# A change to a kernel

A Trainium2 kernel in Tile. Each change is traced through the code before it is run; then its result is given, and at the end why.

## The inputs

From the reference program:

~~~python
D_MODEL = 1024
BATCH = 1
SEQ = 1024
DEPTH = 2
DEC_BATCH = 1
DEC_SEQ = 256
PAST_LEN = 128
HEAD_DIM = 64
A_HEADS = 4
A_VDIM = 2 * HEAD_DIM
B_HEADS = 4
C_HEADS = 4
MEM_TOKENS = 256
GRID_W = 64
NA_ROWS = 8
NA_COLS = 16
T5_BUCKETS = 32
T5_MAX_DIST = 128
Q_BLOCK = 128
D_FF = 2816
CONV_WIDTH = 3
EPS = 1e-6
A_QK = A_HEADS * HEAD_DIM
A_V = A_HEADS * A_VDIM
B_W = B_HEADS * HEAD_DIM
C_W = C_HEADS * HEAD_DIM
MIX_WIDTH = A_V + B_W + C_W
IN_SPLITS = (A_QK, A_QK, A_QK, A_QK, A_V, B_W, B_W, B_W, C_W)
IN_WIDTH = 4 * A_QK + A_V + 3 * B_W + C_W
kernel_name = 'hymba_diff_natten_mem_encoder'
_drawn_inputs = setup_inputs
def setup_inputs(seed: int = 0) -> dict:
    key = jax.random.key(seed)
    ks = jax.random.split(key, 32)
    nrm = jax.random.normal
    f32 = jnp.float32
    def gain(k, shape):
        return 1.0 + 0.02 * nrm(k, shape, f32)
    return {
        'x_prompt': nrm(ks[0], (BATCH, SEQ, D_MODEL), f32),
        'x_sample': nrm(ks[1], (DEC_BATCH, DEC_SEQ, D_MODEL), f32),
        'mem_prompt': nrm(ks[2], (BATCH, MEM_TOKENS, D_MODEL), f32),
        'mem_sample': nrm(ks[3], (DEC_BATCH, MEM_TOKENS, D_MODEL), f32),
        'norm1_g': gain(ks[4], (DEPTH, D_MODEL)),
        'w_in': nrm(ks[5], (DEPTH, D_MODEL, IN_WIDTH), f32) * D_MODEL ** -0.5,
        'qn_a': gain(ks[6], (DEPTH, HEAD_DIM)),
        'kn_a': gain(ks[7], (DEPTH, HEAD_DIM)),
        'lam_q1': 0.1 * nrm(ks[8], (DEPTH, HEAD_DIM), f32),
        'lam_k1': 0.1 * nrm(ks[9], (DEPTH, HEAD_DIM), f32),
        'lam_q2': 0.1 * nrm(ks[10], (DEPTH, HEAD_DIM), f32),
        'lam_k2': 0.1 * nrm(ks[11], (DEPTH, HEAD_DIM), f32),
        'subln_g': gain(ks[12], (DEPTH, A_VDIM)),
        'rel_bias': 0.5 * nrm(ks[13], (T5_BUCKETS, A_HEADS), f32),
        'qn_b': gain(ks[14], (DEPTH, HEAD_DIM)),
        'kn_b': gain(ks[15], (DEPTH, HEAD_DIM)),
        'na_bias': 0.5 * nrm(ks[16], (DEPTH, B_HEADS, 2 * NA_ROWS - 1, 2 * NA_COLS - 1), f32),
        'mem_g': gain(ks[17], (DEPTH, D_MODEL)),
        'w_mem_kv': nrm(ks[18], (DEPTH, D_MODEL, 2 * C_W), f32) * D_MODEL ** -0.5,
        'qn_c': gain(ks[19], (DEPTH, HEAD_DIM)),
        'kn_c': gain(ks[20], (DEPTH, HEAD_DIM)),
        'w_out': nrm(ks[21], (DEPTH, MIX_WIDTH, D_MODEL), f32) * MIX_WIDTH ** -0.5,
        'norm2_g': gain(ks[22], (DEPTH, D_MODEL)),
        'w_up': nrm(ks[23], (DEPTH, D_MODEL, 2 * D_FF), f32) * D_MODEL ** -0.5,
        'conv_w': nrm(ks[24], (DEPTH, CONV_WIDTH, 2 * D_FF), f32) * CONV_WIDTH ** -0.5,
        'conv_b': 0.01 * nrm(ks[25], (DEPTH, 2 * D_FF), f32),
        'w_down': nrm(ks[26], (DEPTH, D_FF, D_MODEL), f32) * D_FF ** -0.5,
    }
def setup_inputs(seed=0):
    import zlib
    import numpy as np
    out = dict(_drawn_inputs(seed))
    spreads = {}
    factors = {'qn_a': 4.185,
     'kn_a': 4.14,
     'lam_q1': 2.99,
     'subln_g': 3.866,
     'qn_b': 8.0,
     'kn_b': 8.0,
     'mem_g': 8.0,
     'qn_c': 8.0,
     'kn_c': 8.0,
     'norm2_g': 3.002,
     'conv_b': 5.872}
    for name, (base, spread) in spreads.items():
        noise = np.random.default_rng([zlib.crc32(name.encode()), seed]).standard_normal(out[name].shape)
        drawn = base * np.exp(spread * noise) if base else spread * noise
        out[name] = __import__('jax').numpy.asarray(drawn.astype(out[name].dtype))
    for name, factor in factors.items():
        out[name] = (out[name] * factor).astype(out[name].dtype)
    return out
~~~

## The kernel

This version passes the check below. Parts that the changes do not touch are left out, as marked.

~~~python
import itertools
import math
from contextlib import ExitStack
import numpy as np
import concourse.bass as bass
import concourse.tile as tile
from concourse import mybir
from concourse._compat import with_exitstack
F32 = mybir.dt.float32
F32R = mybir.dt.float32r
I32 = mybir.dt.int32
AF = mybir.ActivationFunctionType
# ... lines 13 to 18 left out
KD = 8
NFF = 22
# ... lines 21 to 26 left out
G_FF = 28
G_MEM = G_FF + 3 * NFF
NG = G_MEM + 4
V_N1, V_N2, V_NM, V_QK, V_SUB, V_CONV = 0, 16, 32, 48, 60, 62
# ... lines 31 to 33 left out
CH = ((256, 4, 0, 0), (512, 2, 0, 2), (512, 2, 512, 6))
# ... lines 35 to 56 left out
):
# ... lines 58 to 63 left out
    pool = ctx.enter_context(tc.tile_pool(name="slots", bufs=NSLOT))
# ... lines 65 to 67 left out
    pp1 = ctx.enter_context(tc.tile_pool(name="pp1", bufs=4, space=PSUM))
    dram = ctx.enter_context(tc.tile_pool(name="scratch", bufs=1, space=DRAM))
    def slot(shape=(1024,), dt=F32, n="s"):
# ... lines 71 to 78 left out
        return pp1.tile([128, *shape], F32, tag="p1", name=nm(n))
# ... lines 80 to 121 left out
    for l in range(L):
# ... lines 123 to 127 left out
        order += [(l, G_FF), (l, G_FF + 1)]
        for j in range(1, NFF + 1):
            up = [(l, G_FF + 3 * j + i) for i in range(2)] if j < NFF else []
            if j == NFF - 1:
                up.reverse()
            order += up[:1] + [(l, G_FF + 3 * j - 1)] + up[1:]
# ... lines 134 to 151 left out
    def w_ahead(n_split, n_load):
        while ws["sp"] < min(ws["gt"] + n_split, len(order)):
            w_split()
        while ws["ld"] < min(ws["sp"] + n_load, len(order)):
            w_load()
    def w_get(l, g, n_split=1, n_load=2):
        i = ws["gt"]
        assert order[i] == (l, g), (order[i], l, g)
        while ws["sp"] <= i:
            w_split()
        ws["gt"] += 1
        w_ahead(n_split, n_load)
        return hls.pop(i)
# ... lines 165 to 176 left out
    def norm_sq(acc, t, i):
        s = slot(t.shape[1:], n="sq")
        act(out=flat(s), in_=flat(t), func=AF.Square)
        def half(x):
            a = x.shape[1] // 2
            dve.tensor_tensor(out=x[:, 0:a], in0=x[:, 0:a], in1=x[:, a:2 * a], op=OP.add)
            return x[:, 0:a]
        def add():
            x = s
            if t.shape[1] == 4 or i == 3:
                x = half(s)
            if not acc:
                acc.append(x)
            else:
                (pol if now else dve).tensor_tensor(out=acc[0], in0=acc[0], in1=x, op=OP.add)
                if t.shape[1] == 4 or i == 2:
                    acc[0] = half(acc[0])
        now = i == 1 and t.shape[1] == 2
        if now:
            add()
        return (lambda: None) if now else add
    def norm_a(xt):
        acc = []
        for i, t in enumerate(xt):
            norm_sq(acc, t, i)()
        return acc
    def norm_root(acc, T, r=None):
        nt = T // 128
        ps = P1(n="pn")
        x = acc[0][:, 0]
# ... lines 207 to 219 left out
    def norm_parts(xt, st, T, g0, hs, ls, every=4):
        rs = []
        def tile(i):
            def f():
                t = xt[i]
# ... lines 225 to 233 left out
                hs.append(h)
                ls.append(lo)
            return f
        return [lambda: rs.append(norm_spread(st(), T))] + [tile(i) for i in range(len(xt))]
    def norm_stat(acc, T, rs):
        nt = T // 128
        st = norm_root(acc, T, rs)
# ... lines 241 to 248 left out
    def gain_tile(t, i, g0, hs, ls, beside=False):
        a = t.shape[1]
        h, lo = slot(t.shape[1:], F32R, n="hh"), slot(t.shape[1:], F32R, n="hl")
        g = [vcol(g0 + a * i + j) for j in range(a)]
        if beside:
            y = slot(t.shape[1:], n="xg")
            for j in range(a):
                act(out=y[:, j], in_=t[:, j], func=AF.Copy, scale=g[j])
            copy(flat(h), flat(y))
            pol.tensor_tensor(out=flat(lo), in0=flat(y), in1=f32(flat(h)), op=OP.subtract)
        else:
            for j in range(a):
                act(out=h[:, j], in_=t[:, j], func=AF.Copy, scale=g[j])
            for j in range(a):
                dve.scalar_tensor_tensor(out=lo[:, j], in0=t[:, j], scalar=g[j], in1=f32(h[:, j]),
                                         op0=OP.mult, op1=OP.subtract)
        hs.append(h)
        ls.append(lo)
    def gain_split(xt, g0):
        hs, ls = [], []
        for i, t in enumerate(xt):
            gain_tile(t, i, g0, hs, ls)
# ... lines 271 to 325 left out
    def lambdas():
# ... lines 327 to 331 left out
        dve.tensor_reduce(out=e[:, 0:4], in_=pr.rearrange("p a b c -> p (a b) c"), op=OP.add, axis=AX.X)
# ... lines 333 to 377 left out
    def mem_norm(l):
# ... lines 379 to 383 left out
        def sq():
            d["acc"] = norm_a(d["mt"])
        def stat():
            d["spread"] = norm_stat(d["acc"], 512, rsx[:, l, 10:14])
# ... lines 388 to 390 left out
    def mem_products(l, due):
# ... lines 392 to 394 left out
        for i in range(2):
            wh, wl = w_view(w_get(l, G_MEM + i, 2, 2), 8)
# ... lines 397 to 400 left out
            sq.append(qk_square(ps, 512))
        g = [w_view(w_get(l, G_MEM + 2 + i, 2, 2), 4) for i in range(2)]
# ... lines 403 to 434 left out
    def load_x(src, c):
        T, a, _, i0 = CH[c]
        ts = []
        for i in range(KD // a):
            t = slot((a, T), n="x")
            dma(out=flat(t), in_=src[i0 + i])
            ts.append(t)
# ... lines 442 to 445 left out
    def v_units(l, u, g, H, c):
# ... lines 447 to 450 left out
        def unit(tp):
            ps = []
            def f():
                ps.append(P1((2, 256), n="pv"))
                for t in range(2):
                    for k in range(KD):
                        wh, wl = g[k // 4]
                        t1 = 128 * (2 * tp + t)
                        ah, al = fk(H[0], c, k)[:, t1:t1 + 128], fk(H[1], c, k)[:, t1:t1 + 128]
# ... lines 460 to 462 left out
            def e():
                if not vt:
                    vt.append(slot((4, 256), n="vt"))
# ... lines 466 to 473 left out
    def v_get(l, u):
        return [w_view(w_get(l, 2 * u + i, 0 if u != 1 else 1, 1), 4) for i in range(2)]
    def v_begin(l, H):
        g = v_get(l, 2)
        units = v_units(l, 2, g, H, 0)
        units[0][0]()
        early[l] = (g, units)
    def projections(l, H, er, hook):
# ... lines 482 to 484 left out
        def due(at, f):
            later.append((at, next(count), f))
# ... lines 487 to 497 left out
        for c in range(3):
            for i, u in enumerate(us):
                if len(g) == i:
                    g.append(v_get(l, u))
                hook("v", 2 * c + i)
                units = v_units(l, u, g[i], H, c) if c or i or not begun else begun[1]
# ... lines 504 to 517 left out
        for i, (name, p, kind) in enumerate(COLS):
# ... lines 519 to 523 left out
            wh, wl = w_view(w_get(l, G_COL + i, 2 if i == 13 else 1, 2), 8)
            z = slot(n="z")
            grp["z"].append(z)
            for c in (1, 0, 2):
                T, _, t0, _ = CH[c]
                ps = P1(n="pc")
                for k in range(KD):
                    mm3(ps[:, :T], wh[:, k], wl[:, k], fk(H[0], c, k), fk(H[1], c, k), k == 0, k == KD - 1)
# ... lines 532 to 571 left out
        for c in range(3):
            hook("v", 8 + c)
            for k, (f, e) in enumerate(v_units(l, 1, g, H, c)):
# ... lines 575 to 592 left out
    def pipe(steps, filler):
        ticks = {}
        for t, st in enumerate(steps):
            for place, lag, f in st:
                ticks.setdefault(t + lag, []).append((place, t, f))
# ... lines 598 to 609 left out
    def softmax4(st, src, p):
        dve.tensor_reduce(out=st[:, 0:4], in_=src, op=OP.min, axis=AX.X)
        for i in range(4):
            expo(p[:, i], src[:, i], st[:, i:i + 1], st[:, 4 + i:5 + i])
    def panel_step(qk, bias, v_ap, osb):
        d = {}
        def s0():
# ... lines 617 to 628 left out
            dve.tensor_reduce(out=st[:, 0:4], in_=src, op=OP.min, axis=AX.X)
# ... lines 630 to 652 left out
    def c_steps(l, osb, S):
# ... lines 654 to 687 left out
        for p in range(2):
# ... lines 689 to 691 left out
            for qb in range(0, 8, 2):
# ... lines 693 to 695 left out
                st.append(panel_step(qk, None, v_ap(0), lambda p=p, qb=qb: osb[6 + p][0][:, qb:qb + 2, :]))
# ... lines 697 to 699 left out
            st.append(panel_step(qk, None, v_ap(1), lambda p=p: osb[6 + p][1]))
            out.append((prep(p), st))
        return out
    def b_step(i, p, osb, S):
# ... lines 704 to 711 left out
        def s0():
# ... lines 713 to 715 left out
            for hd in range(2):
# ... lines 717 to 728 left out
                d["p"].append(s)
# ... lines 730 to 733 left out
        def s1():
            d["at"] = []
            for hd in range(2):
# ... lines 737 to 746 left out
                d["at"].append(at)
            if nkt == 5:
                for hd in range(2):
                    dve.tensor_copy(d["at"][hd][0:64, 4], p5[0:64, hd])
# ... lines 751 to 762 left out
    def b_steps(l, osb, S):
        def prep(p):
            r = {}
            cp = dve.tensor_copy if p else copy
            def load(hd, i):
                def f():
# ... lines 769 to 778 left out
                    if i == 0:
# ... lines 780 to 784 left out
                        S["bt", p].append((bt, bi))
# ... lines 786 to 788 left out
            def split(hd, i):
                def f():
                    t = r.pop((hd, i))
                    if i == 0:
# ... lines 793 to 795 left out
                        S["bs", p].append(sp)
# ... lines 797 to 803 left out
        for p in range(2):
# ... lines 805 to 812 left out
            out.append((prep(p), st))
        return out
    def a_step(l, h, qb, osb, S):
# ... lines 816 to 818 left out
        def half(c):
            st = d["st"]
            H = S["a", h]
            q, (kh, kl) = H["q"][c], H["k"][c]
# ... lines 823 to 826 left out
            d["p"].append(p)
            m, bl = st[:, c:c + 1], st[:, 2 + c:3 + c]
            ml, mr = st[:, 4 + c:5 + c], st[:, 6 + c:7 + c]
            if hi < 1024:
                dve.tensor_reduce(out=mr, in_=ps[:, hi:], op=OP.min, axis=AX.X)
            if lo:
                dve.tensor_reduce(out=ml, in_=ps[:, :lo], op=OP.min, axis=AX.X)
# ... lines 834 to 872 left out
    def a_sample(l, h, osb, S):
        d = {}
        def s0():
            st = stats()
            H = S["a", h]
            sp, kl, tb = H["sp"], H["skl"], S["tb"][h // 2][:, h % 2]
# ... lines 879 to 916 left out
    def a_prep(l, h, osb, S):
        p, r0 = h // 2, 64 * (h % 2)
        H = S["a", h] = {"q": [None, None], "k": [None, None]}
        r = {}
        cp = copy if h else dve.tensor_copy
        def load_s():
# ... lines 923 to 935 left out
            H["vs"] = vs
        def split_s():
# ... lines 938 to 942 left out
            H.update(sp=sp, skl=kl)
        def load(n):
            def f():
                if n == "q1":
                    H["va"] = slot((8, 128), n="va")
                    dma(out=H["va"], in_=vd[l][p][2:10, :, 128 * (h % 2):128 * (h % 2) + 128].rearrange("t p n -> p t n"))
# ... lines 949 to 951 left out
        def split(n):
            def f():
# ... lines 954 to 956 left out
                H[n[0]][int(n[1]) - 1] = x[0] if n[0] == "q" else x
# ... lines 958 to 995 left out
    def out_pieces(l, stage, MIX, X, src):
# ... lines 997 to 999 left out
        def piece(gi, c, m0, nm_):
            T, a, _, i0 = CH[c]
            def f():
                if gi not in hold:
                    hold[gi] = [x.rearrange("p (m k n) -> p m k n", m=nmc, k=len(ks)) for x in w_get(l, G_OUT + g0 + gi, 1, 1)]
# ... lines 1005 to 1012 left out
                if X[c][m // a] is None:
                    X[c][m // a] = slot((a, T), n="x")
                    dma(out=flat(X[c][m // a]), in_=src[i0 + m // a])
                x = X[c][m // a][:, m % a:m % a + nm_]
# ... lines 1017 to 1024 left out
                if stage < 2 and (m + nm_) % a == 0:
                    xt, i = X[c][m // a], i0 + m // a
                    X[c][m // a] = None
                    stores.append(lambda: dma(out=xd[i], in_=flat(xt)))
# ... lines 1029 to 1031 left out
        for gi in range(n):
            for c in range(3):
                for m0 in range(0, nmc, 2 if c == 0 else 1):
                    pieces.append((gi, c, piece(gi, c, m0, 2 if c == 0 else 1)))
        return pieces
    def ff_up(H, w):
        wh, wl = w_view(w, 8)
        z = {}
        def piece(c, k0, k1):
            def f():
# ... lines 1042 to 1049 left out
                for k in range(k0, k1):
                    mm3(o, wh[:, k], wl[:, k], fk(H[0], c, k), fk(H[1], c, k), k == 0, k == KD - 1)
# ... lines 1052 to 1056 left out
    def ff_conv(l, t, z, a, s):
        w0, w1, w2, b = [vcol(V_CONV + (l * 44 + t) * 4 + i) for i in range(4)]
        out = []
        for acc, c, n in ((a, 1, 1024), (s, 0, 256)):
            def src(c=c):
                return z[0][:, :256] if c == 0 else flat(z[1])
            def f(acc=acc, n=n, src=src):
                act(out=acc, in_=src(), func=AF.Identity, scale=w1, bias=b)
                dve.scalar_tensor_tensor(out=acc[:, 1:n], in0=src()[:, 0:n - 1], scalar=w0, in1=acc[:, 1:n],
                                         op0=OP.mult, op1=OP.add)
            def g(acc=acc, n=n, src=src):
                dve.scalar_tensor_tensor(out=acc[:, 0:n - 1], in0=src()[:, 1:n], scalar=w2, in1=acc[:, 0:n - 1],
# ... lines 1069 to 1071 left out
    def ff_act(av, sv, ag, sg, au, silu=False):
        out = []
        for a, g, n in ((av, ag, 1024), (sv, sg, 256)):
# ... lines 1075 to 1082 left out
            out.append(f)
# ... lines 1084 to 1104 left out
    def ff_down(X, *parts):
        out = []
        for c in range(3):
            T, a, t0, _ = CH[c]
            def step(c, m0, n, T=T, a=a, t0=t0):
                def f():
# ... lines 1111 to 1117 left out
                    x = X[c][m0 // a][:, m0 % a:m0 % a + n]
# ... lines 1119 to 1123 left out
    def layer(l, H, er, hook, tail):
        S = {"tb": [None, None]}
# ... lines 1126 to 1143 left out
        projections(l, H, er, hk)
        mark(nc, f"att{l}")
        MIX = [[[None] * (KD // CH[c][1]) for c in range(3)] for _ in range(2)]
        X = [[None] * (KD // CH[c][1]) for c in range(3)]
# ... lines 1148 to 1150 left out
        for h in range(4):
            steps.append(a_sample(l, h, osb, S))
            steps += [a_step(l, h, qb, osb, S) for qb in range(8)]
        at = {}
        def on(t, f):
            at.setdefault(t, []).append(f)
# ... lines 1157 to 1171 left out
        add(t_a + 3, lambda: [(2600, f) for _, _, f in out_pieces(l, 0, MIX, X, xin if l == 0 else xd)])
# ... lines 1173 to 1186 left out
        add(ta[2] + 6, lambda: [(1300, f) for _, _, f in out_pieces(l, 1, MIX, X, xd)])
        last = {}
        def drop():
# ... lines 1190 to 1194 left out
            last["p"] = out_pieces(l, 2, MIX, X, xd)
# ... lines 1196 to 1219 left out
        def nb(c):
            H2[0][c], H2[1][c] = [], []
            return norm_parts(X[c], lambda: st[c], CH[c][0], V_N2 + 8 * l, H2[0][c], H2[1][c], 4)
        def nr(c):
            st[c] = norm_root(st[c], CH[c][0])
        w_ahead(2, 1)
        for c in (1, 2):
            for i in range(len(X[c])):
                X[c][i] = slot((CH[c][1], CH[c][0]), n="x")
                dma(out=flat(X[c][i]), in_=xd[CH[c][3] + i])
        roots(2, 6, 10)()
        scale((2, 2), (3, 2), eng=None)()
        fin = [f for _, f in done((2, 2), (3, 2))]
        n1, n2, n0 = nb(1), nb(2), nb(0)
        at = {5: fin[:1], 6: fin[1:], 10: [lambda: nr(1)], 13: n1[:2], 14: n1[2:3],
              15: [lambda: w_ahead(2, 1)] + n1[3:4], 17: n1[4:]}
        i = 0
        adds = []
        for c in (1, 2, 0):
            mine = [f for _, cc, f in pcs if cc == c]
            st[c] = []
            per = len(mine) // len(X[c])
            for k, f in enumerate(mine):
                f()
                while adds:
                    adds.pop()()
                if k % per == per - 1:
                    adds.append(norm_sq(st[c], X[c][k // per], k // per))
                for g in at.get(i, ()):
                    g()
                i += 1
        MIX = None
        mark(nc, f"ffn{l}")
        pend = []
        def flush(k=1):
            for _ in range(k):
                if pend:
                    pend.pop(0)()
        au_prev, dn = None, []
        for j in range(NFF):
            t0 = G_FF + 3 * j
            end = j == NFF - 1
            av, sv = slot(n="av"), small()
            if end:
                break
            pv, zv = ff_up(H2, w_get(l, t0, 1, 1))
            if j == 0:
                pg, zg = ff_up(H2, w_get(l, t0 + 1, 1, 1))
                cv = ff_conv(l, j, zv, av, sv)
                for f in pv[:1] + [lambda: nr(2)] + pv[1:2] + adds + pv[2:4] + pg[:1] + n2[:3] + \
                        pg[1:2] + [lambda: nr(0)] + n2[3:4] + pg[2:3] + n2[4:] + pg[3:4]:
                    f()
                for f in pv[4:5] + n0 + pv[5:8] + cv[:2] + pg[4:8] + pv[8:] + cv[2:] + pg[8:]:
                    f()
            else:
                for i, f in enumerate(pv):
                    f()
                    flush(1)
                cv = ff_conv(l, j, zv, av, sv)
                pend += cv
                wd = w_get(l, G_FF + 3 * (j - 1) + 2, 1, 1)
                dn = ff_down(X, (wd, au_prev))
                pg, zg = ff_up(H2, w_get(l, t0 + 1, 1, 1))
                for i, f in enumerate(pg):
                    f()
                    flush(1)
                    for _ in range(2):
                        if dn:
                            dn.pop(0)()
            ag, sg = slot(n="ag"), small()
            au_prev = {}
            pend += ff_conv(l, 22 + j, zg, ag, sg) + ff_act(av, sv, ag, sg, au_prev)
        pg, zg = ff_up(H2, w_get(l, t0 + 1, 1, 1))
        for f in pg[8:] + pg[:8]:
            f()
            flush(1)
        ag, sg = slot(n="ag"), small()
        cv = ff_conv(l, 22 + j, zg, ag, sg)
        pend += cv[2:] + [lambda: act(out=sg, in_=sg, func=AF.Silu)] + cv[:2] + [lambda: act(out=ag, in_=ag, func=AF.Silu)]
        wd = w_get(l, t0 - 1, 1, 1)
        dn = ff_down(X, (wd, au_prev))[:12]
        pv, zv = ff_up(H2, w_get(l, t0, 1, 1))
        au = {}
        cv, ac = ff_conv(l, j, zv, av, sv), ff_act(av, sv, ag, sg, au, True)
        for i, f in enumerate(pv[8:] + pv[:8]):
            f()
            if i == 1:
                pend += cv[2:] + ac[1:]
            flush(1)
# ... lines 1309 to 1315 stand in the diff
        for i, f in enumerate(late[:4]):
            flush(1)
            f()
            tail(X, 0, i)
            if dn:
                dn.pop(0)()
        for f in dn:
            f()
        for i, f in enumerate(late[4:]):
            f()
            tail(X, 1 + i // 8, i % 8)
    with tc.manual_schedule():
        dma(out=vc, in_=vec)
        X = [[]]
        for k in range(2):
            t = slot((4, 256), n="x")
            dma(out=flat(t), in_=xin[k])
            X[0].append(t)
            w_load()
        prologue()
        to_sel = constants()
        w_ahead(0, 4)
        X += [load_x(xin, c) for c in (1, 2)]
        state = {}
        def fresh():
            state["H"] = [[[] for _ in range(3)] for _ in range(2)]
            state["er"], state["spread"] = slot(n="er"), {}
            state["acc"] = [[] for _ in range(3)]
        def stat1(c, l):
            T, _, t0, _ = CH[c]
            b0 = (0, 2, 6)[c]
            state["spread"][c] = norm_stat(state["acc"][c], T, rsx[:, l, b0:b0 + T // 128])
        def rows(c):
            state["spread"].pop(c)(state["er"], ROW[c])
        def tables(what, i, l):
            if what == "v":
                if i == 0:
                    state["mem"] = mem_norm(l)
                if i in (0, 3, 4, 5):
                    state["mem"][(0, 3, 4, 5).index(i)]()
                if i == 3 or i == 5:
                    w_ahead(i // 2, 1)
            if what == "stat":
                stat1(i, l)
            if what == "col" and i == 0:
                na_rows(l)
            if what == "col" and 6 <= i < 10:
                na_load(l, i - 6)
            if what == "col" and 8 <= i < 12:
                na_mask(l, i - 8)
            if what == "col" and i in (1, 2, 3):
                rows(i - 1)
        def hook0(what, i):
            if what == "v" and i < 3:
                c = i
                if c:
                    for k, t in enumerate(X[c]):
                        gain_tile(t, k, V_N1, state["H"][0][c], state["H"][1][c])
                state["acc"][c] = norm_a(X[c])
            if (what, i) == ("col", 3):
                lambdas()
                t5_load()
            if (what, i) == ("col", 5):
                t5_table()
            tables(what, i, 0)
# ... lines 1381 to 1386 stand in the diff
                        dma(out=yout[CH[c][3] + i // 2], in_=flat(X[c][i // 2]))
                    return
                if (c, i) == (0, 0):
# ... lines 1390 to 1400 stand in the diff
                        v_begin(l + 1, state["H"])
            return tail
        def hook1(what, i):
            tables(what, i, 1)
        fresh()
        for l in range(L):
            if l == 0:
                for k, t in enumerate(X[0]):
                    gain_tile(t, k, V_N1, state["H"][0][0], state["H"][1][0])
                    w_split(dve)
                to_sel()
            layer(l, state["H"], state["er"], (hook0, hook1)[l], make_tail(l))
def _layout(inputs):
    a = {k: np.asarray(v) for k, v in inputs.items()}
    f = np.float32
    def feat(xp, xs):
        out = np.empty((10, 128, 1024), f)
        xs = xs.T.reshape(2, 4, 128, 256).transpose(0, 2, 1, 3)
        out[0:2] = xs.reshape(2, 128, 1024)
        for c in range(2):
            xc = xp[512 * c:512 * c + 512].T.reshape(4, 2, 128, 512).transpose(0, 2, 1, 3)
            out[2 + 4 * c:6 + 4 * c] = xc.reshape(4, 128, 1024)
        return out
    xin = feat(a["x_prompt"][0], a["x_sample"][0])
    mem = np.concatenate([a["mem_prompt"][0], a["mem_sample"][0]], 0)
    memin = mem.T.reshape(4, 2, 128, 512).transpose(0, 2, 1, 3).reshape(4, 128, 1024)
    def col(w, c):
        return w[:, c:c + 128].reshape(8, 128, 128).transpose(1, 0, 2).reshape(128, 1024)
    def vunit(w, c):
        return w[:, c:c + 256].reshape(2, 4, 128, 256).transpose(0, 2, 1, 3).reshape(2, 128, 1024)
    gran = np.empty((L, NG, 128, 1024), f)
    for l in range(L):
        wi = a["w_in"][l]
        for u, c in enumerate((1024, 1280, 2048)):
            gran[l, 2 * u:2 * u + 2] = vunit(wi, c)
        base = {"q1": 0, "q2": 256, "k1": 512, "k2": 768, "qb": 1536, "kb": 1792, "qc": 2304}
        for i, (name, p, _) in enumerate(COLS):
            gran[l, G_COL + i] = col(wi, base[name] + 128 * p)
        wo = a["w_out"][l].reshape(8, 128, 8, 128)
        for g0, n, nmc, ks in OUT_ST:
            for g in range(n):
                w = wo[list(ks)][:, :, g * nmc:g * nmc + nmc]
                gran[l, G_OUT + g0 + g] = w.transpose(1, 2, 0, 3).reshape(128, 1024)
        for j in range(NFF):
            gran[l, G_FF + 3 * j] = col(a["w_up"][l], 128 * j)
            gran[l, G_FF + 3 * j + 1] = col(a["w_up"][l], 2816 + 128 * j)
            gran[l, G_FF + 3 * j + 2] = a["w_down"][l][128 * j:128 * j + 128]
        gran[l, G_MEM] = col(a["w_mem_kv"][l], 0)
        gran[l, G_MEM + 1] = col(a["w_mem_kv"][l], 128)
        gran[l, G_MEM + 2:G_MEM + 4] = vunit(a["w_mem_kv"][l], 256)
    vec = np.zeros((128, VEC_W), f)
    for l in range(L):
        vec[:, V_N1 + 8 * l:V_N1 + 8 * l + 8] = a["norm1_g"][l].reshape(8, 128).T
        vec[:, V_N2 + 8 * l:V_N2 + 8 * l + 8] = a["norm2_g"][l].reshape(8, 128).T
        vec[:, V_NM + 8 * l:V_NM + 8 * l + 8] = a["mem_g"][l].reshape(8, 128).T
        for i, n in enumerate(("qn_a", "kn_a", "qn_b", "kn_b", "qn_c", "kn_c")):
            vec[:, V_QK + 6 * l + i] = np.tile(a[n][l], 2)
        vec[:, V_SUB + l] = a["subln_g"][l]
        for t in range(44):
            o = V_CONV + (l * 44 + t) * 4
            vec[:, o:o + 3] = a["conv_w"][l][:, 128 * t:128 * t + 128].T
            vec[:, o + 3] = a["conv_b"][l][128 * t:128 * t + 128]
    lamv = np.stack([a["lam_q1"], a["lam_q2"], a["lam_k1"], a["lam_k2"]])
    cst = np.zeros((128, CST_W), f)
    cst[:, C_ID:C_ID + 128] = np.eye(128)
    cst[:, C_ONE:C_ONE + 128] = 1.0
    cols = np.arange(64)
    lo = np.clip(cols - 8, 0, 48)
    win = (cols[None, :] >= lo[:, None]) & (cols[None, :] < lo[:, None] + 16)
    cst[:, C_MASK:C_MASK + 64] = np.tile(np.where(win, 0.0, BIG), (2, 1))
    for i in range(4):
        for hd in range(2):
            cst[64 * hd:64 * hd + 64, C_SUM + 70 + hd] = 1.0
            for r in (0, 32, 64, 96):
                cst[r + 2 * i + hd, C_BC + 128 * i + 64 * hd:C_BC + 128 * i + 64 * hd + 64] = 1.0
    onehot = np.zeros((32, 512), f)
    for n in range(512):
        rp = n - 255
        m = abs(rp)
        b = m if m < 8 else 7 + sum(m >= t for t in (8, 12, 16, 23, 32, 46, 64, 91))
# ... lines 1481 to 1485 left out
def kernel(**inputs):
# ... lines 1487 to 1493 left out
    for name in _INS:
        x = np.ascontiguousarray(laid[name])
        arrays[f"in_{name}_dram"] = x
        args.append(nc.dram_tensor(f"in_{name}_dram", x.shape, _mybir.dt.from_np(x.dtype), kind="ExternalInput").ap())
    args.append(nc.dram_tensor("out_0_dram", (10, 128, 1024), F32, kind="ExternalOutput").ap())
# ... lines 1499 to 1506 left out
~~~

## The check

Each version is built for the chip and then run in the instruction-level simulator with its race detector on. The run must end, and the outputs must be finite and agree with the reference within bounds. A version can fail by a data race, a semaphore race, a deadlock, NaN or inf, wrong values, a read of memory that it has not written, or a refusal by the build. The simulator fills memory that was never written with NaN and refuses most reads of bytes that still belong to an earlier tile. Tile gives a tile its slot at its first write; tiles of one tag take their slots in the order in which the code first writes them, while other ready work may be reordered; a deadlock over slots is found when the kernel is built.

## Change 1, to the kernel above

~~~diff
--- before.py
+++ after.py
@@ -1309,7 +1309,7 @@
             if i > 1 and len(dn) > 6:
                 dn.pop(0)()
         pend += ff_end(l, j, zv, av, ag, au)
-        wd2 = w_get(l, G_FF + 3 * (NFF - 1) + 2, 4, 1)
+        wd2 = w_get(l, G_FF + 3 * (NFF - 1) + 2, 0, 1)
         late = ff_down(X, (wd2, au))[:12] + ff_down(X, (wd, au_prev), (wd2, au))[12:]
         while len(pend) > 4:
             flush(1)
@@ -1381,6 +1381,9 @@
         def make_tail(l):
             last = l == L - 1
             late = []
+            def begin(xt, c, k):
+                gain_tile(xt[k], k, V_N1 + 8 * (l + 1), state["H"][0][c], state["H"][1][c], c > 0)
+                late.append(norm_sq(state["acc"][c], xt[k], k))
             def tail(X, c, i):
                 if last:
                     if i % 2 == 1:
@@ -1390,11 +1393,15 @@
                     fresh()
                 while late:
                     late.pop(0)()
+                if c == 1 and i in (0, 2):
+                    begin(X[0], 0, i // 2)
+                if c == 1 and i in (1, 3, 5):
+                    w_ahead((i + 1) // 2 + i // 5, 1)
                 if i % 2 == 1:
                     k = i // 2
                     dma(out=xd[CH[c][3] + k], in_=flat(X[c][k]))
-                    gain_tile(X[c][k], k, V_N1 + 8 * (l + 1), state["H"][0][c], state["H"][1][c], c > 0)
-                    late.append(norm_sq(state["acc"][c], X[c][k], k))
+                    if c:
+                        begin(X[c], c, k)
                     if (c, i) == (2, 7):
                         late.pop()()
                     if (c, i) == (1, 7):
~~~

### Trace

1. The hunks.
- Hunk 1: the last down weight of the layer is fetched with `w_get(l, G_FF + 3 * (NFF - 1) + 2, 0, 1)` instead of `4, 1`. It touches the counters `ws["sp"]`, `ws["ld"]`, `ws["gt"]`, the dictionary `hls` and the "slots" pool.
- Hunk 2: a helper `begin(xt, c, k)` holds the gain split and the square that the tail used to issue inline. It touches `state["H"]`, `state["acc"]`, `late` and slots hh, hl, sq.
- Hunk 3: for the sample chunk (c = 0) the two `begin` calls move to (1,0) and (1,2), and `w_ahead` is called at (1,1), (1,3), (1,5). Chunks 1 and 2 keep `begin` at odd i.

2. Is the granule order still met? `w_get` asserts `order[i] == (l, g)` and moves `gt` by one, whatever `n_split` is. `w_ahead` moves only `sp` and `ld`. The last entries of a layer in `order` are: for j = 21 the reversed up pair around 3·21−1, then for j = 22 only (l, G_FF+65). The calls are t0+1, t0−1, t0, then G_FF+3·21+2 = G_FF+65. The assertion sees the same sequence.

3. The counters, by hand. Let g be `gt` after the wd2 call. The preceding `w_get(l, t0, 1, 1)` had already split one ahead, which is wd2, so sp = g at least. `w_ahead(0, 1)` splits nothing more and keeps one load past sp.
- (1,1): (1+1)//2 + 1//5 = 1, giving sp = g+1.
- (1,3): 4//2 + 0 = 2, giving sp = g+2.
- (1,5): 6//2 + 5//5 = 4, giving sp = g+4 and ld = g+5.

The old call reached g+4 and g+5 directly. At (1,7) `v_begin` finds the same counters in both versions, so both gets pop pairs that already exist.

4. At (1,5) two splits run with one granule loaded. Does `w_split` find its raw tile? Its body is not printed. The old call, with ld = sp+1, asked for four splits in one loop before any `w_load`, a harder form of the same request. Whatever serves a split beyond `ld` was already exercised with more granules missing, so nothing in the new calls asks for a new ability.

5. Which steps finish X[0]? CH[0] is (256, 4, 0, 0), so two tiles of (4,256). The loop `for i, f in enumerate(late[:4])` calls `tail(X, 0, i)`. That is four steps for eight feature blocks, two blocks each: tile 0 is final after i = 1, tile 1 after i = 3. The second loop starts at `late[4:]`, with `tail(X, 1 + i // 8, i % 8)`. So `begin(X[0], 0, 0)` at (1,0) and `begin(X[0], 0, 1)` at (1,2) are traced after every add into X[0]. The later steps write `X[c][m0 // a]` with c = 1 or 2 only, and the `dn` leftovers run before the second loop. Both reads see final data.

6. Is `state["H"]` the new one? `fresh()` runs under `(c, i) == (0, 0)`, before all `begin` calls. Appends to H[0][0] come in the order k = 0, 1, so `fk` finds blocks 0–3, then 4–7. `norm1_g` uses g0 + 4·i + j as before. `beside` is `c > 0`, False for c = 0, the same arithmetic as the old argument. Values match.

7. The deferred adds share `late`, now with two chunks interleaved. Do they mix accumulators?
- (1,0): late is empty; square of X[0][0], add A0 queued.
- (1,1): A0 runs, halving (4,256) to (2,256) and setting acc[0]; then begin(X[1],1,0) queues B0.
- (1,2): B0 sets acc[1]; begin(X[0],0,1): i == 1 but shape[1] is 4, so `now` is False, and A1 is queued.
- (1,3): A1 adds (2,256) to (2,256), then halves to (1,256); begin(X[1],1,1) has `now` True and adds at once. acc[1] holds B0's tile, since B0 ran at (1,2).
- (1,5): begin(X[1],1,2) queues its add; (1,6) runs it; (1,7): begin queues tile 3, run at (2,0).
- (2,7): `late.pop()()` needs an entry. begin(X[2],2,3) has just queued one and `while late` cleared the rest first.

Each closure holds its own `acc` list, `state["acc"][c]` evaluated at the call, so no mixing occurs. The loop variables do not leak either: `begin` takes xt, c, k as arguments.

8. Readers of the moved products. `v_begin` at (1,7) uses `units[0][0]`, chunk 0, which multiplies with all eight blocks of H[0][0] and H[1][0]. Those are written at (1,0) and (1,2). acc[0] is complete at (1,3), before any `norm_stat` hook of the next layer.

9. Slots: can the new order exhaust the pool? NSLOT and the small-tile routing are not printed, so only the difference is formed.
- Old, from the wd2 call: 4 splits = 8 slots plus a raw one, then by (0,3) four more for H chunk 0, with X[0]'s two released.
- New, through (0,3): one raw ahead, X[0]'s two kept, no H of chunk 0. That is 2+1 against 4+8+1 at the end of chunk 0.
- (1,0): +2 H, X[0][0] ends. (1,1): +2 weights. (1,2): +2 H, X[0][1] ends. (1,3): +2 weights. (1,5): +4 weights.

After (1,5) both hold 4 for H chunk 0 and 8+1 for weights. In between, new is lower: after (1,3) weights hold 4+1 rather than 8+1. Transient sq tiles: A0's is halved in place and kept as acc[0], as before. At (1,2) one new sq meets a weight share 6 slots lower. At no traced point does the new version hold more, so no slot wait can close on a later instruction through need alone.

10. Engine queues around the additions. `gain_tile` without `beside` uses ACT copies and `dve.scalar_tensor_tensor`, both SBUF operands that existed before; the split instructions are unchanged too. The Pool add at i = 1 for chunk 1 reads acc[1] written by DVE at (1,2), an edge the old order had too. DRAM: `dma(out=xd[...])` stays at odd i, and X[0] is only read by both the store and `begin`, so no write pairs with either. No PSUM tile is added.

11. The last layer. `tail` returns before `begin` and `w_ahead` when `last` is true, and both loops clamp with `len(order)`. wd2 is already split by the earlier get, so `hls.pop(i)` has its entry.

12. Weighing. No ordering, value or index fault appears. The riskiest new access is the late read of X[0] at (1,0) and (1,2) together with its product in `v_begin` at (1,7); `for i, f in enumerate(late[4:])` with `tail(X, 1 + i // 8, i % 8)` places it after the last write and before the first use. The residue is the unprinted slot allocation, where the count difference never goes upward. The forecast is that the version passes.

Verdict before the run: it passes the check (chance of passing: 89 in 100).

### Result

The version passed the check.

## Why change 1 passed

A near version deadlocked:

~~~text
DeadlockException: Deadlock detected!
Tile pq418_3122 (needed by I-3123, InstMatmult from kernel.py::313) is waiting for a slot of tag 'p1' of pool 'pp1' (bufs=4); all of that tag's slots are held by pq416_3108, pq417_3111, pv399_2958, pv414_3056.
[cut]
~~~

From that version to this one:

~~~diff
--- before.py
+++ after.py
@@ -1382,7 +1382,7 @@
             last = l == L - 1
             late = []
-            def begin(c, k):
-                gain_tile(X[c][k], k, V_N1 + 8 * (l + 1), state["H"][0][c], state["H"][1][c], c > 0)
-                late.append(norm_sq(state["acc"][c], X[c][k], k))
+            def begin(xt, c, k):
+                gain_tile(xt[k], k, V_N1 + 8 * (l + 1), state["H"][0][c], state["H"][1][c], c > 0)
+                late.append(norm_sq(state["acc"][c], xt[k], k))
             def tail(X, c, i):
                 if last:
@@ -1395,5 +1395,5 @@
                     late.pop(0)()
                 if c == 1 and i in (0, 2):
-                    begin(0, i // 2)
+                    begin(X[0], 0, i // 2)
                 if c == 1 and i in (1, 3, 5):
                     w_ahead((i + 1) // 2 + i // 5, 1)
@@ -1402,5 +1402,5 @@
                     dma(out=xd[CH[c][3] + k], in_=flat(X[c][k]))
                     if c:
-                        begin(c, k)
+                        begin(X[c], c, k)
                     if (c, i) == (2, 7):
                         late.pop()()
~~~

The easiest break was the name `X` once `begin` moved out of `tail`. Inside `tail(X, c, i)` that name is the list `layer` passes in. A helper defined in `make_tail` has no such parameter, so by Python scoping a bare `X` is the kernel-level list, filled from `xin` by `X[0].append(t)` and `X += [load_x(xin, c) for c in (1, 2)]`. Here `def begin(xt, c, k)` uses `xt[k]`, and the calls pass `X[0]` or `X[c]` from `tail`.

The near version had `begin(c, k)` reading `X[c][k]`, hence the input tiles, at the end of layer 0. That late read keeps their ten "slots" slots (two and four plus four tiles) through the whole layer, and would also feed the next layer stale values (not run).

The build stopped with `pq418_3122` waiting for a 'p1' slot while `pv399_2958`, `pv414_3056` and two pq tiles held all four. The message is cut and does not name the input tiles. Likely the evictions of those pv tiles could not get a slot for their SBUF outputs. The deciding rule, that a slot frees only after its last reader, comes from Tile's behaviour; which list is read comes from the code. In this version the other moves stand unchanged from the near one, and it passed.

On a chip. No chip run of this version is shown, and a pass in the simulator leaves that open.

The trace in hindsight. Step 7 decided it, though only in passing: "`begin` takes xt, c, k as arguments". It did not say that a bare `X` would be the kernel's input list, which is the actual hazard; step 5 took the tiles as the layer's without testing the binding.

Step 10 is false in "acc[1] written by DVE at (1,2)": with `acc` empty, `add` only runs `acc.append(x)`, so that tile was written by the ACT Square at (1,1).

Steps 4 and 9 rest on the unprinted `w_split` and NSLOT; the pass settles, for the build, that splits and slots fit.

To carry over. When inline code moves into a helper defined outside the function whose parameter it used, check which object each free name now binds to, and whether a late read of it keeps old tiles' slots held.
